# A change to a kernel

A Trainium2 kernel in Tile. Each change is traced through the code before it is run; then its result is given, and at the end why.

## The inputs

From the reference program:

~~~python
D_MODEL = 1024
BATCH = 1
SEQ = 512
DEPTH = 2
GRID_W = 64
CTX_LEN = 256
N_EVEN = (DEPTH + 1) // 2
N_ODD = DEPTH // 2
S5_WIDTH = D_MODEL // 2
S5_GROUP = 16
S5_GROUPS = S5_WIDTH // S5_GROUP
S5_STATE = 64
NA_WIDTH = D_MODEL - S5_WIDTH
NA_HEAD_DIM = 64
NA_HEADS = NA_WIDTH // NA_HEAD_DIM
NA_WIN_R = 8
NA_WIN_C = 16
IN_WIDTH = S5_WIDTH + 3 * NA_WIDTH
MIX_WIDTH = S5_WIDTH + NA_WIDTH
D_FF = 4 * D_MODEL
N_MOD = 6
EPS = 1e-6
NEG_INF = -1e30
kernel_name = 'hybrid_s5_natten_fnet_dit_trunk'
_drawn_inputs = setup_inputs
def setup_inputs(seed: int = 0) -> dict:
    key = jax.random.key(seed)
    ks = jax.random.split(key, 24)
    f32 = jnp.float32
    def nrm(k, shape, std):
        return jax.random.normal(k, shape, f32) * std
    G, P, H = S5_GROUPS, S5_STATE, S5_GROUP
    x = nrm(ks[0], (BATCH, SEQ, D_MODEL), 1.0)
    c = nrm(ks[1], (BATCH, D_MODEL), 1.0)
    ctx = nrm(ks[2], (BATCH, CTX_LEN, D_MODEL), 1.0)
    c_ctx = nrm(ks[3], (D_MODEL,), 1.0)
    w_mod = nrm(ks[4], (DEPTH, D_MODEL, N_MOD * D_MODEL), 0.5 * D_MODEL ** -0.5)
    b_mod = nrm(ks[5], (DEPTH, N_MOD * D_MODEL), 0.02)
    norm_g = 1.0 + nrm(ks[6], (DEPTH, 4, D_MODEL), 0.05)
    w_in = nrm(ks[7], (N_EVEN, D_MODEL, IN_WIDTH), D_MODEL ** -0.5)
    w_out_even = nrm(ks[8], (N_EVEN, MIX_WIDTH, D_MODEL), MIX_WIDTH ** -0.5)
    s5_lam_re = -0.5 + nrm(ks[9], (N_EVEN, 2, G, P), 0.01)
    s5_lam_im = math.pi * jnp.arange(P, dtype=f32) + nrm(ks[10], (N_EVEN, 2, G, P), 0.01)
    s5_log_dt = jax.random.uniform(ks[11], (N_EVEN, 2, G), f32, minval=math.log(1e-3), maxval=math.log(1e-1))
    s5_b_re = nrm(ks[12], (N_EVEN, 2, G, P, H), (2.0 * H) ** -0.5)
    s5_b_im = nrm(ks[13], (N_EVEN, 2, G, P, H), (2.0 * H) ** -0.5)
    s5_c_re = nrm(ks[14], (N_EVEN, 2, G, H, P), (2.0 * P) ** -0.5)
    s5_c_im = nrm(ks[15], (N_EVEN, 2, G, H, P), (2.0 * P) ** -0.5)
    s5_d = nrm(ks[16], (N_EVEN, S5_WIDTH), 1.0)
    s5_w_glu = nrm(ks[17], (N_EVEN, S5_WIDTH, S5_WIDTH), S5_WIDTH ** -0.5)
    na_rpb = nrm(ks[18], (N_EVEN, NA_HEADS, 2 * NA_WIN_R - 1, 2 * NA_WIN_C - 1), 0.1)
    w_fourier = nrm(ks[19], (N_ODD, D_MODEL, D_MODEL), D_MODEL ** -0.5)
    w_ff1 = nrm(ks[20], (DEPTH, D_MODEL, D_FF), D_MODEL ** -0.5)
    w_ff2 = nrm(ks[21], (DEPTH, D_FF, D_MODEL), D_FF ** -0.5)
    return {'x': x, 'c': c, 'ctx': ctx, 'c_ctx': c_ctx, 'w_mod': w_mod, 'b_mod': b_mod, 'norm_g': norm_g,
            'w_in': w_in, 'w_out_even': w_out_even, 's5_lam_re': s5_lam_re, 's5_lam_im': s5_lam_im,
            's5_log_dt': s5_log_dt, 's5_b_re': s5_b_re, 's5_b_im': s5_b_im, 's5_c_re': s5_c_re,
            's5_c_im': s5_c_im, 's5_d': s5_d, 's5_w_glu': s5_w_glu, 'na_rpb': na_rpb,
            'w_fourier': w_fourier, 'w_ff1': w_ff1, 'w_ff2': w_ff2}
def setup_inputs(seed=0):
    import zlib
    import numpy as np
    out = dict(_drawn_inputs(seed))
    spreads = {}
    factors = {'s5_lam_re': 8.0,
     's5_b_re': 3.148,
     's5_b_im': 3.249,
     's5_c_re': 3.163,
     's5_c_im': 3.212,
     'na_rpb': 8.0}
    for name, (base, spread) in spreads.items():
        noise = np.random.default_rng([zlib.crc32(name.encode()), seed]).standard_normal(out[name].shape)
        drawn = base * np.exp(spread * noise) if base else spread * noise
        out[name] = __import__('jax').numpy.asarray(drawn.astype(out[name].dtype))
    for name, factor in factors.items():
        out[name] = (out[name] * factor).astype(out[name].dtype)
    return out
~~~

## The kernel

This version passes the check below. Parts that the changes do not touch are left out, as marked.

~~~python
import math
from contextlib import ExitStack
import concourse.bass as bass
import concourse.tile as tile
from concourse import mybir
F32 = mybir.dt.float32
F32R = mybir.dt.float32r
U32 = mybir.dt.uint32
I32 = mybir.dt.int32
AF = mybir.ActivationFunctionType
ALU = mybir.AluOpType
AX = mybir.AxisListType
PSUM = bass.MemoryType.PSUM
DRAM = bass.MemoryType.DRAM
D = 1024
S = 512
C = 256
FF = 4096
EPS = 1e-6
MULT, ADD, SUB, MAX, MIN = ALU.mult, ALU.add, ALU.subtract, ALU.max, ALU.min
MAGIC = 12582912.0
PI_LO = 3.1415925
TURN = 4294966784.0
# ... lines 24 to 28 left out
class Weights:
    SIZE = 2056
    def __init__(self, nc, raws, pairs):
        self.nc, self.pools = nc, {"wraw": raws, "whi": pairs, "wlo": pairs}
        self.n = {"wraw": 0, "whi": 0, "wlo": 0}
    def _tile(self, dt, tag, n0, n1):
        n = self.n[tag]
        self.n[tag] += 1
        pool = self.pools[tag][n % len(self.pools[tag])]
        t = pool.tile([128, self.SIZE], dt, tag=tag, name=f"{tag}{n}", bufs=self.pools[tag].count(pool))
        return t[:, 0:n0 * n1].rearrange("p (a b) -> p a b", a=n0)
    def raw(self, src, n0, n1):
        t = self._tile(F32, "wraw", n0, n1)
        if src is not None:
            self.nc.sync.dma_start(t, src)
        return t
    def slot(self, n0, n1):
        return self._tile(F32R, "whi", n0, n1), self._tile(F32R, "wlo", n0, n1)
    def split(self, t, n0, n1, pair=None):
        hi, lo = pair or self.slot(n0, n1)
        self.nc.scalar.copy(hi, t)
        self.nc.vector.tensor_tensor(lo, t, hi.bitcast(F32), SUB)
        return hi, lo
    def pair(self, src, n0, n1, pair=None):
        return self.split(self.raw(src, n0, n1), n0, n1, pair)
    def table(self, hi_lo, n0, n1):
        parts = self.slot(n0, n1)
        for t, src in zip(parts, hi_lo):
            self.nc.gpsimd.dma_start(t, src)
        return parts
def interleave(*gens):
    live = list(gens)
    while live:
        for g in list(live):
            for _ in range(g[1]):
                try:
                    next(g[0])
                except StopIteration:
                    live.remove(g)
                    break
def chain(*gens):
    for g in gens:
        yield from g
def trunk(tc, I, out, dump=None):
    nc = tc.nc
    V, A, P, T, SY = nc.vector, nc.scalar, nc.gpsimd, nc.tensor, nc.sync
    es = ExitStack()
    def pool(name, bufs=1, side=None, space=None):
        if space is DRAM:
            return tc.tile_pool(name=name, bufs=bufs, space=space)
        kw = {} if space is None else {"space": space}
        return tc.tile_pool(name=name, bufs=bufs, side=side, reuse_waits="tile", **kw)
    def mm3(ps, lh, ll, rh, rl, start, stop):
        T.matmul(ps, lh, rh, start=start, stop=False)
        T.matmul(ps, lh, rl, start=False, stop=False)
        T.matmul(ps, ll, rh, start=False, stop=stop)
    with es:
        cst = es.enter_context(pool("cst"))
        sml = es.enter_context(pool("sml", bufs=4))
        drp = es.enter_context(pool("drp", space=DRAM))
        wp = es.enter_context(pool("wp", side="right"))
        bigp = es.enter_context(pool("bigp", side="right"))
        ps = es.enter_context(pool("ps", space=PSUM))
        W = Weights(nc, [wp, wp], [wp, wp])
        def ps_mm(nm="mm"):
            return ps.tile([128, 512], F32, tag="mm", name=nm, bufs=6)
        def ps_t(nm="pt"):
            return ps.tile([128, 512], F32, tag="pt", name=nm, bufs=2)
        def big(tag, dt, nm, n=4096):
            return bigp.tile([128, n], dt, tag=tag, name=nm)
        sx = ExitStack()
        s5 = sx.enter_context(pool("s5", side="right"))
        K0 = s5.tile([128, 234], F32, name="K0")
        SY.dma_start(K0, I["cst"])
        cT = K0[:, 0:16].rearrange("p (k c) -> p k c", c=2)
        bm1, bm0, ng = K0[:, 16:24], K0[:, 24:32], K0[:, 32:40]
        lam, ldt, sel = K0[:, 40:168].rearrange("p (c n) -> p c n", c=2), K0[:, 168:232], K0[0:4, 232:234]
        ident = cst.tile([128, 128], F32, name="ident")
        A.dma_start(ident, I["ident"])
        ones = cst.tile([128, 128], F32, name="ones")
        P.memset(ones, 1.0)
        vec = cst.tile([128, 6, 8], F32, name="vec")
        A.dma_start(vec, I["vec"])
        mhalf = cst.tile([128, 1], F32, name="mhalf")
        P.memset(mhalf, -0.5)
        quart = s5.tile([128, 1], I32, name="quart")
        P.memset(quart, 1 << 30)
        nidx = s5.tile([128, 98], I32, name="nidx")
        cs = cst.tile([128, 8, 2], F32, name="cs")
        csr = s5.tile([128, 8, 4], F32R, name="csr")
        A.activation(cs, cT, AF.Tanh, scale=0.5)
# ... lines 120 to 123 left out
        def rstd(src, junk):
            ss = sml.tile([128, 1], F32, tag="ss", name="ss")
            A.activation(junk, src, AF.Square, accum_out=ss)
            ms = sml.tile([128, 1], F32, tag="ms", name="ms")
            P.tensor_scalar(ms, ss, 1.0 / D, EPS, MULT, ADD)
            r = sml.tile([128, 1], F32, tag="rstd", name="rstd")
            P.tensor_tensor(r, ms, mhalf, ALU.pow)
            return r
        def split_to(hi, lo, src):
            A.copy(hi, src)
            V.tensor_tensor(lo, src, hi.bitcast(F32), SUB)
        def gemv_sum(p, layer, slot, bias):
            acc = p.tile([128, D], F32, tag="gacc", name="gacc", bufs=1)
# ... lines 137 to 149 left out
            return acc
        def gemv_row(p, layer, slot, dst, norm, plus):
            acc = yield from gemv_sum(p, layer, slot, True)
            SY.dma_start(dst, I["norm_g"][layer, norm:norm + 1].to_broadcast([128, D]))
            for hf in range(2):
                pg = ps_t("grow")
                cols = slice(hf * 512, hf * 512 + 512)
                T.matmul(pg, ones, acc[:, cols], start=True, stop=True)
                if plus:
                    V.scalar_tensor_tensor(dst[:, cols], pg, 1.0, dst[:, cols], ADD, MULT)
                else:
                    V.tensor_tensor(dst[:, cols], pg, dst[:, cols], MULT)
            yield
        def gemv_cols(p, layer, slot, dst, b, g):
            acc = yield from gemv_sum(p, layer, slot, False)
            pg = ps_t("gcol")
            for k in range(8):
                T.matmul(pg[:, 2 * k:2 * k + 2], acc[:, k * 128:k * 128 + 128], ones[:, 0:2], start=True, stop=True)
            if g is None:
                V.tensor_tensor(dst, pg[:, 0:16:2], vec[:, b], ADD)
            else:
                V.scalar_tensor_tensor(dst, pg[:, 0:16:2], 1.0, vec[:, b], ADD, ADD)
                V.tensor_tensor(dst, dst, vec[:, g], MULT)
            yield
# ... lines 174 to 176 left out
        XY = s5.tile([128, 2, 64, 9], F32, name="XY")
        FK = s5.tile([128, 2, 64, 8], F32, name="FK")
        Fi = s5.tile([128, 32], I32, name="Fi")
        lam8 = s5.tile([128, 32], F32, name="lam8")
        dT = s5.tile([16, 32], F32, name="dT")
        def win(i):
            return W.pair(I["w_in"][0, :, i * 256:(i + 1) * 256].rearrange("(k p) n -> p k n", p=128), 8, 256)
        def proj(dst, wh, wl, xh, xl):
            for k in range(8):
                mm3(dst, wh[:, k], wl[:, k], xh[:, k], xl[:, k], k == 0, k == 7)
# ... lines 187 to 190 left out
        def load_mod(k):
            wm = wmp.tile([128, 8, 2, 128], F32, tag="wm", name="wm")
            for s_, slot in enumerate((1, 0)):
                SY.dma_start(wm[:, :, s_], I["w_mod"][0, :, slot * D + k * 128: slot * D + (k + 1) * 128]
                             .rearrange("(k p) n -> p k n", p=128))
            return wm
        wms = {0: load_mod(0)}
        xt = []
        for t in range(6):
            src = I["xP"][t * 128:(t + 1) * 128] if t < 4 else I["ctx"][(t - 4) * 128:(t - 3) * 128]
            x_ = st1.tile([128, D], F32, name=f"xt{t}")
            (A if t % 2 else SY).dma_start(x_, src)
            xt.append(x_)
        wms[1] = load_mod(1)
        def cmul(dre, dim_, src, bre, bim, t1, t2):
            V.tensor_tensor(t1, src, bre, MULT)
            V.tensor_tensor(t2, src, bim, MULT)
            V.tensor_tensor(dre, t1[:, 0], t2[:, 1], SUB)
            V.tensor_tensor(dim_, t1[:, 1], t2[:, 0], ADD)
        with pool("s5t", side="right") as st:
            def small(nm, n=64):
                return st.tile([128, n], F32, name=nm)
            A.dma_start(dT, I["s5d"])
            A.dma_start(nidx, I["nidx"])
            xs, xn, xp = small("xs"), small("xn"), small("xp")
            def exp_small(dst, src):
                V.tensor_scalar(xs, src, 88.0, -87.0, MIN, MAX)
                V.tensor_scalar(xn, xs, 1.0 / math.log(2.0), MAGIC, MULT, ADD)
                V.tensor_scalar(xn, xn, MAGIC, None, SUB)
                V.scalar_tensor_tensor(xs, xn, -LN2A, xs, MULT, ADD)
                V.scalar_tensor_tensor(xs, xn, -LN2B, xs, MULT, ADD)
                V.tensor_scalar(xp, xs, 1.0 / 5040.0, None, MULT)
                for f in (720.0, 120.0, 24.0, 6.0, 2.0, 1.0):
                    V.scalar_tensor_tensor(xp, xp, 1.0 / f, xs, ADD, MULT)
                V.tensor_scalar(xn, xn, 8388608.0 + 127.0, None, ADD)
                V.tensor_scalar(xn.bitcast(U32), xn.bitcast(U32), 23, None, ALU.logical_shift_left)
                V.scalar_tensor_tensor(dst, xp, 1.0, xn, ADD, MULT)
# ... lines 228 to 255 left out
            pw = st.tile([128, 2, 64, 9], F32, name="pw")
# ... lines 257 to 260 left out
            t1 = st.tile([128, 2, 64, 8], F32, name="ct1")
            t2 = st.tile([128, 2, 64, 8], F32, name="ct2")
# ... lines 263 to 284 left out
            fx = st.tile([128, 2, 64], F32, name="fx")
# ... lines 286 to 293 left out
        su = drp.tile([S, 8, 98], F32, name="su")
        kd = drp.tile([8, 16, 4, 240], F32, name="kd")
        Ac = s5.tile([128, 8, 2], F32, name="Ac")
        Bc = s5.tile([128, 8, 2], F32, name="Bc")
        P.tensor_scalar(bm1, bm1, 1.0, 1.0, MULT, ADD)
        wu = [win(0), win(1)]
        for t in range(6):
            j = zp.tile([128, D], mybir.dt.bfloat16, tag="sq", name="sq", bufs=1)
            V.tensor_scalar(xt[t], xt[t], rstd(xt[t], j), None, MULT)
        pul = [ps_mm("pul") for _ in range(4)]
        def mod_cols(k):
            wm = wms.pop(k)
            wmh = wmp.tile([128, 8, 256], F32R, tag="wmh", name="wmh")
            wml = wmp.tile([128, 8, 256], F32R, tag="wml", name="wml")
# ... lines 308 to 316 left out
            gr = zp.tile([4, 256], F32, tag="gr", name="gr")
# ... lines 318 to 322 left out
        def x_cols(k):
            for i, (hi, lo, t0, n) in enumerate(((lh, ll, 0, 4), (ch, cl, 4, 2))):
                pt = ps_t("ptx")[:, 0:n * 128]
                for j in range(n):
                    T.transpose(pt[:, j * 128:j * 128 + 128], xt[t0 + j][:, k * 128:(k + 1) * 128], ident)
                z = zp.tile([128, 512], F32, tag="z", name="z")[:, 0:n * 128]
                A.activation(hi[:, k], pt, AF.Identity, bias=Bc[:, k, i:i + 1], scale=Ac[:, k, i:i + 1])
                A.activation(z, hi[:, k].bitcast(F32), AF.Identity, bias=Bc[:, k, i:i + 1], scale=-1.0)
                V.scalar_tensor_tensor(lo[:, k], pt, Ac[:, k, i:i + 1], z, MULT, ADD)
# ... lines 332 to 345 left out
        gh = gp.tile([128, 4, S], F32, name="gh")
        qT = gp.tile([128, 4, S], F32, name="qT")
        kT = gp.tile([128, 4, S], F32, name="kT")
        kcT = gp.tile([128, 4, C], F32, name="kcT")
        vl = gp.tile([128, 5, 512], F32, name="vl")
        vc = gp.tile([128, 2, 512], F32, name="vc")
        s5b = sx.enter_context(pool("s5b", side="right"))
        for mt in range(4):
            uT = s5b.tile([128, 8, 98], F32, tag=f"t{1 + mt % 2}", name="uT")
# ... lines 355 to 399 left out
        def s5_params(b):
            g0 = b * 4
            BC = s5b.tile([128, 4, 2, 4, 16], F32, tag="BC", name="BC")
            for hf in range(2):
                SY.dma_start(BC[hf * 64:hf * 64 + 64], I["s5bc"][:, b])
            R = s5b.tile([128, 2, 4, 98], I32, tag="R", name="R", bufs=2)
# ... lines 406 to 410 left out
            Q = s5b.tile([128, 2, 4, 16, 8], F32, tag="Q", name="Q")
            CA = s5b.tile([128, 2, 4, 9, 16], F32, tag="CA", name="CA", bufs=2)
            for d in range(2):
                tmp = s5b.tile([128, 576], F32, tag="qt", name="qt")[:, 0:512].rearrange("p (g h s) -> p g h s", g=4, h=16)
# ... lines 415 to 422 left out
            Qt = s5b.tile([128, 4, 2, 2, 64], F32, tag="Qt", name="Qt", bufs=2)
# ... lines 424 to 429 left out
            for d in range(2):
                tmp = s5b.tile([128, 576], F32, tag="qt", name="qt").rearrange("p (g e h) -> p g e h", g=4, e=9)
# ... lines 432 to 439 left out
            for g2 in range(2):
                kp = ps_t("kp")[0:16].rearrange("p (j d e h) -> p j d e h", j=2, d=2, e=8)
                Kh = s5b.tile([16, 2, 15, 16], F32, tag="Kh", name="Kh")
                dd = s5b.tile([16, 2, 16], F32, tag="dd", name="dd")
# ... lines 444 to 455 left out
            M = s5b.tile([128, 4, 128], F32, tag="M", name="M")
# ... lines 457 to 461 left out
        def s5_scan(b):
# ... lines 463 to 465 left out
            U = s5b.tile([128, 4, 98], F32, tag="U", name="U", bufs=2)
            SY.dma_start(U, su[g0 * 16:g0 * 16 + 64].rearrange("(g h) i j -> (h i) g j", g=4))
            dl = s5b.tile([128, 4, 66], F32, tag="dl", name="dl")
            dc = s5b.tile([128, 4, 32], F32, tag="dc", name="dc")
# ... lines 470 to 478 left out
            t1 = s5b.tile([128, 2, 4, 98], F32, tag="t1", name="t1")
            t2 = s5b.tile([128, 2, 4, 98], F32, tag="t2", name="t2")
# ... lines 481 to 484 left out
            zl = s5b.tile([128, 2, 4, 66], F32, tag="zl", name="zl")
            zc = s5b.tile([128, 2, 4, 32], F32, tag="zc", name="zc")
# ... lines 487 to 490 left out
            def scan(z, dec):
                zf, df = z.rearrange("p c g n -> p c (g n)"), dec.rearrange("p g n -> p (g n)")
                for c in range(2):
                    V.tensor_tensor_scan(zf[0:64, c], df[0:64], zf[0:64, c], 0.0, MULT, ADD)
                    V.tensor_tensor_scan(zf[64:128, c, ::-1], df[64:128, ::-1], zf[64:128, c, ::-1], 0.0, MULT, ADD)
# ... lines 496 to 500 left out
            t1 = s5b.tile([128, 2, 4, 66], F32, tag="t1", name="t1")
            t2 = s5b.tile([128, 2, 4, 66], F32, tag="t2", name="t2")
# ... lines 503 to 505 left out
            St = s5b.tile([128, 2, 4, 64], F32, tag="St", name="St")
# ... lines 507 to 516 left out
            if b % 2 == 0:
                s5_scan.y8 = s5b.tile([64, 8, 128], F32, tag="y8", name="y8")
# ... lines 519 to 529 left out
        def s5_gen():
            for b in range(8):
                yield from s5_scan(b)
                if b + 2 < 8:
                    yield from s5_params(b + 2)
# ... lines 535 to 537 left out
        wd = drp.tile([8, 5, 8, 15, 8], F32, name="wd")
# ... lines 539 to 547 left out
        wp2 = es.enter_context(pool("wp2", side="right"))
        W.pools["whi"] = W.pools["wlo"] = W.pools["wraw"] = [wp, wp, wp2]
        rowp = es.enter_context(pool("rowp", side="right"))
        def row(tag, nm):
            return rowp.tile([128, D], F32, tag=tag, name=nm)
        G1 = row("ra", "G1")
        A2, B2, A4, B4 = (rowp.tile([128, 8], F32, name=n) for n in ("A2", "B2", "A4", "B4"))
        mixx = ExitStack()
        mixp = mixx.enter_context(pool("mixp", side="right"))
        mh = mixp.tile([128, 8, S], F32R, name="mh")
        ml = mixp.tile([128, 8, S], F32R, name="ml")
        nab = mx.enter_context(pool("nab"))
        RM = big("acc", F32, "RM")
# ... lines 561 to 579 left out
        def na_gen():
# ... lines 581 to 592 left out
            def scores(i):
# ... lines 594 to 596 left out
                if h == 0:
                    sums[ct] = sml.tile([128, 8], F32, tag="sm", name="sm")
# ... lines 599 to 604 left out
                nm = sml.tile([128, 1], F32, tag="nm", name="nm")
                V.tensor_reduce(nm, sc[:, 0:w], AX.X, MAX, negate=True)
                A.activation(pes[i % 3][:, 0:w], sc[:, 0:w], AF.Exp, bias=nm, accum_out=sums[ct][:, h:h + 1])
            def turn(i):
                pt = ps_t("ptp").rearrange("p (j n) -> p j n", j=4)
                for j, (o, _, _) in enumerate(cts[i // 8][3]):
                    T.transpose(pt[:, j], pes[i % 3][:, o:o + 128], ident)
                A.copy(pTs[i % 2], pt)
            def values(i):
                ct, h = divmod(i, 8)
                if h == 0:
                    outs[ct] = ps_mm("po").rearrange("p (h d) -> p h d", h=8)
                for j, (_, kn, vv) in enumerate(cts[ct][3]):
                    T.matmul(outs[ct][:, h], pTs[i % 2][0:kn, j], vv[:, h * 64:h * 64 + 64], start=(j == 0), stop=(j == 3))
                if h == 7:
                    rs = sml.tile([128, 8], F32, tag="rs", name="rs")
                    V.reciprocal(rs, sums[ct])
                    V.tensor_tensor(ots.rearrange("p (h d) -> p h d", h=8), outs[ct],
                                    rs[:, :, None].to_broadcast([128, 8, 64]), MULT)
            def to_mix(ct):
                pt = ps_t("pto").rearrange("p (j n) -> p j n", j=4)
                for j in range(4):
                    T.transpose(pt[:, j], ots[:, j * 128:j * 128 + 128], ident)
                split_to(mh[:, 4:8, ct * 128:ct * 128 + 128], ml[:, 4:8, ct * 128:ct * 128 + 128], pt)
# ... lines 629 to 638 left out
        def glu_gen():
            gHL = big("acc", F32R, "gHL").rearrange("p (c k n) -> p c k n", c=2, k=4)
            gH, gL = gHL[:, 0], gHL[:, 1]
            for k in range(4):
                e1 = nab.tile([128, 512], F32, tag="e1", name="e1")
# ... lines 644 to 655 left out
            for m in range(4):
                pz = ps_mm("pz")
                for k in range(4):
                    mm3(pz, wh[:, k, m * 128:m * 128 + 128], wl[:, k, m * 128:m * 128 + 128], gH[:, k], gL[:, k],
                        k == 0, k == 3)
                tz = nab.tile([128, 512], F32, tag="e1", name="tz")
                A.activation(tz, pz, AF.Tanh)
                V.scalar_tensor_tensor(tz, tz, 1.0, gh[:, m], ADD, MULT)
                split_to(mh[:, m], ml[:, m], tz)
                yield
        def wout(i, pair=None):
            hf, kk = divmod(i, 2)
            return W.pair(I["w_out"][kk * 512:kk * 512 + 512, hf * 512:hf * 512 + 512]
                          .rearrange("(k p) n -> p k n", p=128), 4, 512, pair)
        wo = {}
        def side_gen():
            yield from gemv_row(nab, 0, 2, G1, 1, False)
            yield from gemv_cols(nab, 0, 4, A2, 0, 4)
            yield from gemv_cols(nab, 0, 3, B2, 1, None)
            for i in range(3):
                wo[i] = wout(i)
                yield
# ... lines 678 to 683 left out
        h = hp.tile([128, 4, D], F32, name="h")
        wkp = es.enter_context(pool("wkp"))
        def wide(nm):
            return wkp.tile([128, D], F32, tag="rt", name=nm, bufs=3)
        def residual(t, src, G):
            junk = wkp.tile([128, 512], F32, tag="z", name="sq", bufs=2).bitcast(mybir.dt.bfloat16)
            V.scalar_tensor_tensor(src, src, rstd(src, junk), G, MULT, MULT)
            V.tensor_tensor(h[:, t], h[:, t], src, ADD)
        def normed(t):
            m = wide("m")
            V.tensor_scalar(m, h[:, t], rstd(h[:, t], m), None, MULT)
            return m
        def halves(t):
            return t.rearrange("p (c n) -> p c n", c=2)[:, :, 0:2048].rearrange("p c (k n) -> p c k n", k=8)
        def to_cols(i, ns, Ac, Bc, hi, lo):
            for k0 in range(0, 8, 2):
                pt = ps_t("ptn").rearrange("p (j n) -> p j n", j=2)
                for j in range(2):
                    k = k0 + j
                    for t in range(2):
                        T.transpose(pt[:, j, t * 128:t * 128 + 128], ns[2 * i + t][:, k * 128:(k + 1) * 128], ident)
                for j in range(2):
                    k = k0 + j
                    a, b = Ac[:, k:k + 1], Bc[:, k:k + 1]
                    z = wkp.tile([128, 512], F32, tag="z", name="z", bufs=2)[:, 0:256]
                    if j:
                        V.tensor_scalar(z, pt[:, j], a, b, MULT, ADD)
                        split_to(hi[:, i, k], lo[:, i, k], z)
                    else:
                        A.activation(hi[:, i, k], pt[:, j], AF.Identity, bias=b, scale=a)
                        A.activation(z, hi[:, i, k].bitcast(F32), AF.Identity, bias=b, scale=-1.0)
                        V.scalar_tensor_tensor(lo[:, i, k], pt[:, j], a, z, MULT, ADD)
        def acc_tile(name):
            return big("acc", F32, name).rearrange("p (t d) -> p t d", t=4)
        acts = None
        def act_tile(nm):
            return acts.tile([128, 514], F32R, tag="ah", name=nm + "h", bufs=6), \
                acts.tile([128, 514], F32R, tag="al", name=nm + "l", bufs=6)
        def small_tile(dt, nm):
            return acts.tile([128, 512], dt, tag="rl", name=nm, bufs=2)
        def load1(layer, c):
            return W.pair(I["w_ff1"][layer, :, c * 256:(c + 1) * 256].rearrange("(k p) n -> p k n", p=128), 8, 256)
        def load2(layer, p_, hf):
            return W.pair(I["w_ff2"][layer, p_ * 512:(p_ + 1) * 512, hf * 512:(hf + 1) * 512]
                          .rearrange("(k p) n -> p k n", p=128), 4, 512)
        om = acc_tile("om")
        f0 = [big(t, F32R, "f0" + t, 4104) for t in ("fh", "fl")]
        wox = ExitStack()
        woe = wox.enter_context(pool("woe"))
        wo[3] = wout(3, [woe.tile([128, 4, 512], F32R, name=n) for n in ("woh", "wol")])
        def wout_mm(t, hf):
            pt = ps_mm("po")
            for k in range(8):
                wh, wl = wo[2 * hf + k // 4]
                tk = slice(t * 128, t * 128 + 128)
                mm3(pt, mh[:, k, tk], ml[:, k, tk], wh[:, k % 4], wl[:, k % 4], k == 0, k == 7)
            A.copy(om[:, t, hf * 512:hf * 512 + 512], pt)
        fh, fl = halves(f0[0]), halves(f0[1])
        ns = {}
        w1 = {}
# ... lines 744 to 757 left out
        rw = es.enter_context(pool("rw"))
        A1r = rw.tile([128, D], F32, name="A1r")
        G2 = rw.tile([128, D], F32, tag="rb", name="G2")
        G3 = row("ra", "G3")
        if dump:
            dump("h0a", h)
        def mlp(layer, fh, fl, w1, G, late, extra, done, tail):
            acc = acc_tile("facc")
            act = {}
            def ff1(f, half=None):
# ... lines 768 to 780 left out
                ah, al = act[f]
                rl = small_tile(F32, "rl")[:, 0:n1 - n0]
                A.activation(rl, pf, AF.Relu)
                A.activation(ah[:, n0:n1], rl, AF.Square)
                V.tensor_tensor(rl, rl, rl, MULT)
                V.tensor_tensor(al[:, n0:n1], rl, ah[:, n0:n1].bitcast(F32), SUB)
            def ff2(p_):
                ws = [load2(layer, p_, hf) for hf in range(2)]
# ... lines 789 to 792 left out
                for hf, t in order:
                    pt = ps_t("pff") if p_ == 7 and t else ps_mm("pff")
                    for j in range(4):
                        ah, al = act[p_ * 4 + j]
                        tk = slice(t * 128, t * 128 + 128)
                        mm3(pt, ah[:, tk], al[:, tk], ws[hf][0][:, j], ws[hf][1][:, j], j == 0, j == 3)
                    dst = acc[:, t, hf * 512:hf * 512 + 512]
                    if p_ == 0:
                        A.copy(dst, pt)
                    else:
                        V.tensor_tensor(dst, dst, pt, ADD)
                    if p_ == 7 and hf == 1:
                        residual(t, acc[:, t], G)
                        done(t)
# ... lines 807 to 820 left out
                        ff1(4 * p_ + 5 + f)
            for _ in extra:
                pass
        hd = drp.tile([S, D], F32, name="hd")
        hr = drp.tile([255, D], F32, name="hr")
        hv = hd.rearrange("(r c i) d -> c r i d", c=8, i=8)
        alt = rw.tile([1, 258], F32R, name="alt")
        zero = rw.tile([1, 512], F32R, name="zero")
        x256 = rw.tile([128, 2, 4], F32R, name="x256")
        Bq = rw.tile([128, 5], F32, name="Bq")
        fo = {}
        def tables():
            al = wkp.tile([128, 512], F32, tag="z", name="al", bufs=2)[0:1, 0:258]
            SY.dma_start(al, I["alt"])
            A.copy(alt, al)
            zf = wkp.tile([128, 512], F32, tag="z", name="zf", bufs=2)[0:1]
            P.memset(zf, 0.0)
            A.copy(zero, zf)
            fo["S"] = W.table([I["tabS"][c].rearrange("(k p) n -> p k n", p=128) for c in range(2)], 4, 514)
            fo["f"] = [big(t, F32R, "f1" + t, 4104) for t in ("fh", "fl")]
        def fold_cols(E, m):
            V.tensor_tensor(E[:, 1:512], m[:, 1:512], m[:, 1023:512:-1], ADD)
        def fold_again(E, m):
            for i, op in ((1, SUB), (0, ADD)):
                V.tensor_tensor(m[:, i * 256 + 1:i * 256 + 256], E[:, 1:256], E[:, 511:256:-1], op)
                V.tensor_tensor(m[:, i * 256:i * 256 + 1], m[:, 0:1], m[:, 512:513], op)
        def gemv_fold(p):
            acc = yield from gemv_sum(p, 1, 0, True)
            E = wide("Eb")
            fold_cols(E, acc)
            fold_again(E, acc)
            pg = ps_t("gfold")
            for e in range(4):
                T.matmul(pg[:, 2 * e:2 * e + 2], acc[:, e * 128:e * 128 + 128], ones[:, 0:2],
                         start=True, stop=True)
            A.activation(Bq[:, 0:4], pg[:, 0:8:2], AF.Copy, scale=math.sqrt(512.0))
            T.matmul(pg[0:1, 8:10], E[:, 256:257], ones[:, 0:2], start=True, stop=True)
            A.activation(Bq[0:1, 4:5], pg[0:1, 8:9], AF.Copy, scale=math.sqrt(512.0))
            yield
        def fold(t):
            for b in range(2):
                SY.dma_start(hv[2 * t + b], h[b * 64:b * 64 + 64, t])
            m = wide("m")
            V.scalar_tensor_tensor(m, h[:, t], rstd(h[:, t], m), A1r, MULT, MULT)
            eo = wide("eo").rearrange("p (c n) -> p c n", c=2)
            fold_cols(eo[:, 0], m)
            V.tensor_tensor(eo[:, 1, 1:512], m[:, 1:512], m[:, 1023:512:-1], SUB)
            fold_again(eo[:, 0], m)
            for i, op in ((2, ADD), (3, SUB)):
                V.tensor_tensor(m[:, i * 256 + 1:i * 256 + 256], eo[:, 1, 1:256], eo[:, 1, 511:256:-1], op)
            A.copy(m[:, 512:513], eo[:, 1, 256:257])
            P.memset(m[:, 768:769], 0.0)
            split_to(x256[:, 0, t:t + 1], x256[:, 1, t:t + 1], eo[:, 0, 256:257])
            cw = slice(t * 1024, t * 1024 + 1024)
            split_to(fo["f"][0][:, cw], fo["f"][1][:, cw], m)
        def stage1(t):
            Th, Tl = fo["S"]
            if t == 0:
                fo["P"] = [ps_mm("pst") for _ in range(5)]
                for p_ in fo["P"]:
                    T.matmul(p_, zero[:, 0:128], zero, start=True, stop=False)
            ps4, nq = fo["P"][0:4], fo["P"][4]
            def tr(dst, l, c0, c1):
                T.matmul(dst, l[0], Th[:, t, c0:c1], start=False, stop=False)
                T.matmul(dst, l[0], Tl[:, t, c0:c1], start=False, stop=False)
                T.matmul(dst, l[1], Th[:, t, c0:c1], start=False, stop=False)
            for e in range(8):
                l = [f[:, t * 1024 + e * 128:t * 1024 + e * 128 + 128] for f in fo["f"]]
                tr(ps4[e // 2][:, (e % 2) * 256:(e % 2) * 256 + 256], l, *((2, 258) if e < 4 else (258, 514)))
                if e < 4:
                    tr(nq[:, 264 + 2 * e:266 + 2 * e], l, 0, 2)
            tr(nq[0:1, 0:258], [x256[:, c, t:t + 1] for c in range(2)], 0, 258)
            if t == 3:
                for p_ in fo["P"]:
                    T.matmul(p_, zero[:, 0:128], zero, start=False, stop=True)
        def done0(t):
            if t > 1:
                stage1(t - 2)
            if t:
                fold(t - 1)
        mlp(0, fh, fl, w1, G2, lambda: to_cols(1, ns, A2, B2, fh, fl), chain(
            gemv_row(rw, 0, 5, G2, 3, False), gemv_row(rw, 1, 1, A1r, 0, True), gemv_fold(rw),
            gemv_row(rw, 1, 2, G3, 1, False), gemv_cols(rw, 1, 4, A4, 2, 5), gemv_cols(rw, 1, 3, B4, 3, None)),
            done0, tables)
        if dump:
            dump("h0b", h)
        fold(3)
        SY.dma_start(hr.rearrange("t (o d) -> o t d", o=2), hd[257:512].rearrange("t (o d) -> o t d", o=2)[:, ::-1])
        stage1(2)
        stage1(3)
        WF = I["w_fourier"]
        wq = {}
        def stack3(src, o, hs, ls):
            n = src.shape[1]
            f = wkp.tile([128, 512], F32, tag="z", name="s3", bufs=2)
            P.memset(f[0:65], 0.0)
            rh = small_tile(F32R, "rh")[0:1, 0:n]
            A.copy(rh, src)
            for r in hs:
                A.copy(f[r:r + 1, 0:n], rh.bitcast(F32))
            for r in ls:
                V.tensor_tensor(f[r:r + 1, 0:n], src, rh.bitcast(F32), SUB)
            A.copy(o, f[0:65, 0:n])
        def mapw(q, pair=None):
            cols = slice(q * 256, q * 256 + 256)
            t = W.raw(None, 8, 256)
            wr, wv = t[:, 0:4], t[:, 4:8]
            for o in range(2):
                SY.dma_start(wr[:, 2 * o:2 * o + 2], WF[o:512:2, cols].rearrange("(k p) n -> p k n", p=128))
            SY.dma_start(wv[1:128, 0], I["wfr"][1:255:2, cols])
            SY.dma_start(wv[:, 1], I["wfr"][255:511:2, cols])
            SY.dma_start(wv[:, 2:4], I["wfr"][0:511:2, cols].rearrange("(k p) n -> p k n", p=128))
            P.memset(wv[0:1, 0], 0.0)
            hi, lo = pair or W.slot(8, 256)
            ws = wide("ws").rearrange("p (k n) -> p k n", k=4)
            V.tensor_tensor(ws, wr, wv, ADD)
            split_to(hi[:, 0:4], lo[:, 0:4], ws)
            V.tensor_tensor(wr, wr, wv, SUB)
            P.memset(wr[0:1, 0], 0.0)
            split_to(hi[:, 4:8], lo[:, 4:8], wr)
            w5 = small_tile(F32, "w5")[0:1, 0:256]
            SY.dma_start(w5, WF[512:513, cols])
            wn = rw.tile([65, 256], F32R, tag="wn", name="wn", bufs=4)
            stack3(w5, wn, (0, 64), (32,))
            wq[q] = hi, lo, wn
        fo["D"] = W.table([I["tabD"][c].rearrange("(k p) n -> p k n", p=128) for c in range(2)], 2, 1026)
        mapw(0)
        ps4, nq = fo["P"][0:4], fo["P"][4]
        PE_ = [f[:, 0:1032].rearrange("p (e n) -> p e n", e=4) for f in fo["f"]]
        PS_ = [f[:, 1032:2056].rearrange("p (e n) -> p e n", e=4) for f in fo["f"]]
        for i in range(2):
            pe = ps4[i].rearrange("p (e n) -> p e n", e=2)
            V.tensor_tensor(pe[:, :, 0], pe[:, :, 0], Bq[:, 2 * i:2 * i + 2], ADD)
            split_to(PE_[0][:, 2 * i:2 * i + 2, 2:258], PE_[1][:, 2 * i:2 * i + 2, 2:258], pe)
        split_to(PE_[0][:, :, 0:2], PE_[1][:, :, 0:2], nq[:, 264:272].rearrange("p (e n) -> p e n", e=4))
        V.tensor_tensor(nq[0:1, 2:3], nq[0:1, 2:3], Bq[0:1, 4:5], ADD)
        p2 = [a[0:1, 0:258] for a in act_tile("p2")]
        split_to(p2[0], p2[1], nq[0:1, 0:258])
        for i in range(2):
            split_to(PS_[0][:, 2 * i:2 * i + 2], PS_[1][:, 2 * i:2 * i + 2],
                     ps4[2 + i].rearrange("p (e n) -> p e n", e=2))
        mapw(1, [f[:, 2056:4104].rearrange("p (k n) -> p k n", k=8) for f in fo["f"]])
        Th, Tl = fo["D"]
        def feat(dst, X, e0, c0, n, row):
            for k in range(2):
                mm3(dst, Th[:, k, c0:c0 + n], Tl[:, k, c0:c0 + n], X[0][:, e0 + k], X[1][:, e0 + k],
                    k == 0, k == 1 and not row)
            if row:
                T.matmul(dst, alt[:, c0:c0 + n], p2[0], start=False, stop=False)
                T.matmul(dst, alt[:, c0:c0 + n], p2[1], start=False, stop=True)
        AB = []
        for m_ in range(4):
            ah, al = act_tile("ab")
            even, c = m_ < 2, (m_ % 2) * 128
            pa = ps_mm("pa")[:, 0:258]
            feat(pa, PE_, 0 if even else 2, c if even else 258 + c, 128, even)
            split_to(ah[:, 0:258], al[:, 0:258], pa)
            pa = ps_mm("pa")[:, 0:256]
            feat(pa, PS_, 2 if even else 0, (770 if even else 514) + c, 128, False)
            split_to(ah[:, 258:514], al[:, 258:514], pa)
            AB.append((ah, al))
        pn = ps_mm("pn")[0:1, 0:258]
        feat(pn, PE_, 0, 256, 1, True)
        ny = rw.tile([65, 258], F32R, name="ny")
        stack3(pn, ny, (0, 32), (64,))
        mapw(2)
        mapw(3)
        SY.dma_start(h[:, 0], hd[0:128])
        SY.dma_start(h[0:1, 1], hd[256:257])
        SY.dma_start(h[1:128, 1], hr[0:127])
        SY.dma_start(h[:, 2], hd[128:256])
        SY.dma_start(h[:, 3], hr[127:255])
        oa = acc_tile("oa")
        def stage3(q, j):
            hi, lo, wn = wq[q]
            cols = slice(q * 256, q * 256 + 256)
            ka = slice(2 + j * 128, 130 + j * 128)
            kb = slice(258 + j * 128, 386 + j * 128)
            def cospart(dst, ks):
                for m_ in range(4):
                    mm3(dst, AB[m_][0][:, ks], AB[m_][1][:, ks], hi[:, m_], lo[:, m_], m_ == 0, False)
                T.matmul(dst, ny[:, ks], wn, start=False, stop=True)
            pq = ps_mm("pq")
            for m_ in range(4):
                mm3(pq[:, 0:256], AB[m_][0][:, kb], AB[m_][1][:, kb], hi[:, 4 + m_], lo[:, 4 + m_], m_ == 0, m_ == 3)
            qs = wkp.tile([128, 512], F32, tag="z", name="qs", bufs=2)[:, 0:256]
            A.copy(qs, pq[:, 0:256])
            pp = ps_mm("pp")
            cospart(pp[:, 0:256], ka)
            V.scalar_tensor_tensor(oa[:, 2 * j, cols], qs, -1.0, pp[:, 0:256], MULT, ADD)
            V.tensor_tensor(oa[:, 2 * j + 1, cols], qs, pp[:, 0:256], ADD)
            if j == 0:
                p2 = ps_mm("p2")[0:2, 0:256]
                cospart(p2, slice(0, 2))
                A.copy(oa[0:1, 1, cols], p2[0:1])
        fh, fl = halves(fo["f"][0]), halves(fo["f"][1])
        ns, w1 = {}, {}
        for q in range(4):
            stage3(q, 0)
        for q in range(4):
            stage3(q, 1)
            if q == 0:
# ... lines 1023 to 1027 left out
        residual(2, oa[:, 2], G3)
        to_cols(0, ns, A4, B4, fh, fl)
        residual(3, oa[:, 3], G3)
        for t in range(2, 4):
# ... lines 1032 to 1034 left out
        def put(t):
            SY.dma_start(out[t * 128:t * 128 + 128], h[:, t])
        G4 = rw.tile([128, D], F32, tag="rb", name="G4")
        mlp(1, fh, fl, w1, G4, lambda: to_cols(1, ns, A4, B4, fh, fl), gemv_row(rw, 1, 5, G4, 3, False), put, lambda: None)
def prepare(i):
    import numpy as np
# ... lines 1041 to 1047 left out
    a["w_in"] = f(i["w_in"])
    a["ident"] = np.eye(128, dtype=np.float32)
    k0 = np.zeros((128, 234), np.float32)
    k0[:, 0:16] = np.stack([i["c"][0], i["c_ctx"]], -1).reshape(8, 128, 2).transpose(1, 0, 2).reshape(128, 16)
    k0[:, 16:24] = i["b_mod"][0, D:2 * D].reshape(8, 128).T
    k0[:, 24:32] = i["b_mod"][0, 0:D].reshape(8, 128).T
    k0[:, 32:40] = i["norm_g"][0, 0].reshape(8, 128).T
    k0[:, 40:104] = np.tile(i["s5_lam_re"][0].reshape(64, 64).T, (2, 1))
    k0[:, 104:168] = np.tile(i["s5_lam_im"][0].reshape(64, 64).T, (2, 1))
    k0[:, 168:232] = i["s5_log_dt"][0].reshape(1, 64)
    k0[0:4, 232:234] = np.tile(np.eye(2), (2, 1))
    a["cst"] = k0
    vec = [i["b_mod"][l, sl * D:(sl + 1) * D] for l, sl in ((0, 4), (0, 3), (1, 4), (1, 3))]
    vec += [i["norm_g"][0, 2], i["norm_g"][1, 2]]
    a["vec"] = f(np.stack(vec).reshape(6, 8, 128).transpose(2, 0, 1))
    bc = np.stack([i["s5_b_re"][0], i["s5_b_im"][0],
                   i["s5_c_re"][0].transpose(0, 1, 3, 2), i["s5_c_im"][0].transpose(0, 1, 3, 2)])
    a["s5bc"] = f(bc.reshape(4, 2, 8, 4, 64, 16).transpose(4, 2, 0, 1, 3, 5))
# ... lines 1066 to 1072 left out
    ck = (8 * (np.arange(4)[:, None, None] - 1) + np.arange(8)[None, None]) + np.zeros((4, 8, 8), int)
    mk = np.zeros((128, 3, 256), np.float32)
    for v, ct in enumerate((0, 1, 3)):
        q, k = cq.reshape(-1, 1) + 16 * ct, ck.reshape(1, -1) + 16 * ct
        c0 = np.clip(q - 8, 0, 48)
        mk[:, v] = np.where((k >= c0) & (k < c0 + 16), 0.0, -1e30)
    a["mask"] = mk.reshape(128, 3, 4, 64)
    a["w_glu"] = f(i["s5_w_glu"][0])
    a["w_out"] = f(i["w_out_even"][0])
    d, i2 = np.arange(256), np.arange(257)
    def two_parts(t):
        t = t.astype(np.float32)
        m, e = np.frexp(t)
        hi = np.ldexp(np.rint(m * 4096.0) / 4096.0, e).astype(np.float32)
        return np.stack([hi, t - hi])
    def angle(p, q, n):
        return 2 * np.pi * ((p[:, None] * q[None]) % n) / n
    even, odd = 2 * np.arange(256), 2 * np.arange(256) + 1
    td = np.zeros((256, 1026))
    td[:, 0:257] = np.cos(angle(d, 2 * i2, 1024))
    td[:, 258:514] = np.cos(angle(d, odd, 1024))
    td[:, 514:770] = np.sin(angle(np.where(d == 0, 256, d), odd, 1024))
    td[:, 770:1026] = np.sin(angle(d, even, 1024))
    a["tabD"] = two_parts(td / 32.0)
    t = np.arange(512).reshape(8, 8, 8).transpose(1, 0, 2).reshape(-1)
    ts = np.zeros((512, 514))
    ts[:, 0] = np.cos(np.pi * t)
    ts[:, 2:258] = np.cos(angle(t, d, 512))
    ts[:, 258:514] = np.sin(angle(t, d, 512))
    a["tabS"] = two_parts(ts / np.sqrt(512.0))
    al = np.zeros((1, 258), np.float32)
    al[0, 0:257] = (1.0 - 2.0 * (i2 % 2)) / 32.0
    a["alt"] = al
    a["wfr"] = f(i["w_fourier"][0][:512:-1])
    a["w_fourier"] = f(i["w_fourier"][0])
    a["w_ff1"] = f(i["w_ff1"])
    a["w_ff2"] = f(i["w_ff2"])
    a["s5d"] = f(i["s5_d"][0].reshape(32, 16).T)
    return a
def kernel(**inputs):
    import numpy as np
    import concourse.bacc as bacc
    from concourse.bass_utils import run_bass_kernel_spmd
    arrays = prepare({k: np.asarray(v) for k, v in inputs.items()})
    nc = bacc.Bacc("TRN2", target_bir_lowering=False, num_devices=1)
    aps = {k: nc.dram_tensor(k, v.shape, mybir.dt.from_np(v.dtype), kind="ExternalInput").ap()
           for k, v in arrays.items()}
    out = nc.dram_tensor("out", (S, D), F32, kind="ExternalOutput").ap()
    with tile.TileContext(nc, schedule_with_timeline_sim=True) as tc:
        trunk(tc, aps, out)
    r = run_bass_kernel_spmd(nc, [arrays], core_ids=[0])
    o = r.results[0]["out"]
    res = np.empty((1, S, D), np.float32)
    res[0, 0:128] = o[0:128]
    res[0, 256] = o[128]
    res[0, 385:512] = o[129:256][::-1]
    res[0, 128:256] = o[256:384]
    res[0, 257:385] = o[384:512][::-1]
    return res
~~~

## The check

Each version is built for the chip and then run in the instruction-level simulator with its race detector on. The run must end, and the outputs must be finite and agree with the reference within bounds. A version can fail by a data race, a semaphore race, a deadlock, NaN or inf, wrong values, a read of memory that it has not written, or a refusal by the build. The simulator fills memory that was never written with NaN and refuses most reads of bytes that still belong to an earlier tile. Tile gives a tile its slot at its first write; tiles of one tag take their slots in the order in which the code first writes them, while other ready work may be reordered; a deadlock over slots is found when the kernel is built.

## Change 1, to the kernel above

~~~diff
--- before.py
+++ after.py
@@ -51,11 +51,6 @@
         return hi, lo
     def pair(self, src, n0, n1, pair=None):
         return self.split(self.raw(src, n0, n1), n0, n1, pair)
-    def table(self, hi_lo, n0, n1):
-        parts = self.slot(n0, n1)
-        for t, src in zip(parts, hi_lo):
-            self.nc.gpsimd.dma_start(t, src)
-        return parts
 def interleave(*gens):
     live = list(gens)
     while live:
@@ -824,20 +819,15 @@
         hd = drp.tile([S, D], F32, name="hd")
         hr = drp.tile([255, D], F32, name="hr")
         hv = hd.rearrange("(r c i) d -> c r i d", c=8, i=8)
-        alt = rw.tile([1, 258], F32R, name="alt")
-        zero = rw.tile([1, 512], F32R, name="zero")
-        x256 = rw.tile([128, 2, 4], F32R, name="x256")
+        alt = rw.tile([1, 258], F32, name="alt")
+        zero = rw.tile([1, 512], F32, name="zero")
+        x256 = rw.tile([128, 4], F32, name="x256")
         Bq = rw.tile([128, 5], F32, name="Bq")
         fo = {}
         def tables():
-            al = wkp.tile([128, 512], F32, tag="z", name="al", bufs=2)[0:1, 0:258]
-            SY.dma_start(al, I["alt"])
-            A.copy(alt, al)
-            zf = wkp.tile([128, 512], F32, tag="z", name="zf", bufs=2)[0:1]
-            P.memset(zf, 0.0)
-            A.copy(zero, zf)
-            fo["S"] = W.table([I["tabS"][c].rearrange("(k p) n -> p k n", p=128) for c in range(2)], 4, 514)
-            fo["f"] = [big(t, F32R, "f1" + t, 4104) for t in ("fh", "fl")]
+            SY.dma_start(alt, I["alt"])
+            P.memset(zero, 0.0)
+            fo["S"] = W.raw(I["tabS"].rearrange("(k p) n -> p k n", p=128), 4, 514)
         def fold_cols(E, m):
             V.tensor_tensor(E[:, 1:512], m[:, 1:512], m[:, 1023:512:-1], ADD)
         def fold_again(E, m):
@@ -870,26 +860,23 @@
                 V.tensor_tensor(m[:, i * 256 + 1:i * 256 + 256], eo[:, 1, 1:256], eo[:, 1, 511:256:-1], op)
             A.copy(m[:, 512:513], eo[:, 1, 256:257])
             P.memset(m[:, 768:769], 0.0)
-            split_to(x256[:, 0, t:t + 1], x256[:, 1, t:t + 1], eo[:, 0, 256:257])
-            cw = slice(t * 1024, t * 1024 + 1024)
-            split_to(fo["f"][0][:, cw], fo["f"][1][:, cw], m)
+            A.copy(x256[:, t:t + 1], eo[:, 0, 256:257])
+            fo[t] = m
         def stage1(t):
-            Th, Tl = fo["S"]
+            TS, m = fo["S"], fo.pop(t)
             if t == 0:
                 fo["P"] = [ps_mm("pst") for _ in range(5)]
                 for p_ in fo["P"]:
                     T.matmul(p_, zero[:, 0:128], zero, start=True, stop=False)
             ps4, nq = fo["P"][0:4], fo["P"][4]
             def tr(dst, l, c0, c1):
-                T.matmul(dst, l[0], Th[:, t, c0:c1], start=False, stop=False)
-                T.matmul(dst, l[0], Tl[:, t, c0:c1], start=False, stop=False)
-                T.matmul(dst, l[1], Th[:, t, c0:c1], start=False, stop=False)
+                T.matmul(dst, l, TS[:, t, c0:c1], start=False, stop=False)
             for e in range(8):
-                l = [f[:, t * 1024 + e * 128:t * 1024 + e * 128 + 128] for f in fo["f"]]
+                l = m[:, e * 128:e * 128 + 128]
                 tr(ps4[e // 2][:, (e % 2) * 256:(e % 2) * 256 + 256], l, *((2, 258) if e < 4 else (258, 514)))
                 if e < 4:
                     tr(nq[:, 264 + 2 * e:266 + 2 * e], l, 0, 2)
-            tr(nq[0:1, 0:258], [x256[:, c, t:t + 1] for c in range(2)], 0, 258)
+            tr(nq[0:1, 0:258], x256[:, t:t + 1], 0, 258)
             if t == 3:
                 for p_ in fo["P"]:
                     T.matmul(p_, zero[:, 0:128], zero, start=False, stop=True)
@@ -943,31 +930,28 @@
             wn = rw.tile([65, 256], F32R, tag="wn", name="wn", bufs=4)
             stack3(w5, wn, (0, 64), (32,))
             wq[q] = hi, lo, wn
-        fo["D"] = W.table([I["tabD"][c].rearrange("(k p) n -> p k n", p=128) for c in range(2)], 2, 1026)
+        TD = W.raw(I["tabD"].rearrange("(k p) n -> p k n", p=128), 2, 1026)
         mapw(0)
         ps4, nq = fo["P"][0:4], fo["P"][4]
-        PE_ = [f[:, 0:1032].rearrange("p (e n) -> p e n", e=4) for f in fo["f"]]
-        PS_ = [f[:, 1032:2056].rearrange("p (e n) -> p e n", e=4) for f in fo["f"]]
+        Pq = big("fh", F32, "Pq", 4104)
+        PE_ = Pq[:, 0:1032].rearrange("p (e n) -> p e n", e=4)
+        PS_ = Pq[:, 1032:2056].rearrange("p (e n) -> p e n", e=4)
         for i in range(2):
             pe = ps4[i].rearrange("p (e n) -> p e n", e=2)
             V.tensor_tensor(pe[:, :, 0], pe[:, :, 0], Bq[:, 2 * i:2 * i + 2], ADD)
-            split_to(PE_[0][:, 2 * i:2 * i + 2, 2:258], PE_[1][:, 2 * i:2 * i + 2, 2:258], pe)
-        split_to(PE_[0][:, :, 0:2], PE_[1][:, :, 0:2], nq[:, 264:272].rearrange("p (e n) -> p e n", e=4))
+            A.copy(PE_[:, 2 * i:2 * i + 2, 2:258], pe)
+        V.tensor_copy(PE_[:, :, 0:2], nq[:, 264:272].rearrange("p (e n) -> p e n", e=4))
         V.tensor_tensor(nq[0:1, 2:3], nq[0:1, 2:3], Bq[0:1, 4:5], ADD)
-        p2 = [a[0:1, 0:258] for a in act_tile("p2")]
-        split_to(p2[0], p2[1], nq[0:1, 0:258])
+        p2 = wkp.tile([128, 512], F32, tag="z", name="p2", bufs=2)[0:1, 0:258]
+        V.tensor_copy(p2, nq[0:1, 0:258])
         for i in range(2):
-            split_to(PS_[0][:, 2 * i:2 * i + 2], PS_[1][:, 2 * i:2 * i + 2],
-                     ps4[2 + i].rearrange("p (e n) -> p e n", e=2))
-        mapw(1, [f[:, 2056:4104].rearrange("p (k n) -> p k n", k=8) for f in fo["f"]])
-        Th, Tl = fo["D"]
+            A.copy(PS_[:, 2 * i:2 * i + 2], ps4[2 + i].rearrange("p (e n) -> p e n", e=2))
+        mapw(1)
         def feat(dst, X, e0, c0, n, row):
             for k in range(2):
-                mm3(dst, Th[:, k, c0:c0 + n], Tl[:, k, c0:c0 + n], X[0][:, e0 + k], X[1][:, e0 + k],
-                    k == 0, k == 1 and not row)
+                T.matmul(dst, TD[:, k, c0:c0 + n], X[:, e0 + k], start=(k == 0), stop=(k == 1 and not row))
             if row:
-                T.matmul(dst, alt[:, c0:c0 + n], p2[0], start=False, stop=False)
-                T.matmul(dst, alt[:, c0:c0 + n], p2[1], start=False, stop=True)
+                T.matmul(dst, alt[:, c0:c0 + n], p2, start=False, stop=True)
         AB = []
         for m_ in range(4):
             ah, al = act_tile("ab")
@@ -1013,7 +997,7 @@
                 p2 = ps_mm("p2")[0:2, 0:256]
                 cospart(p2, slice(0, 2))
                 A.copy(oa[0:1, 1, cols], p2[0:1])
-        fh, fl = halves(fo["f"][0]), halves(fo["f"][1])
+        fh, fl = (halves(big(t, F32R, "f1" + t, 4104)) for t in ("fh", "fl"))
         ns, w1 = {}, {}
         for q in range(4):
             stage3(q, 0)
@@ -1080,11 +1064,6 @@
     a["w_glu"] = f(i["s5_w_glu"][0])
     a["w_out"] = f(i["w_out_even"][0])
     d, i2 = np.arange(256), np.arange(257)
-    def two_parts(t):
-        t = t.astype(np.float32)
-        m, e = np.frexp(t)
-        hi = np.ldexp(np.rint(m * 4096.0) / 4096.0, e).astype(np.float32)
-        return np.stack([hi, t - hi])
     def angle(p, q, n):
         return 2 * np.pi * ((p[:, None] * q[None]) % n) / n
     even, odd = 2 * np.arange(256), 2 * np.arange(256) + 1
@@ -1093,13 +1072,13 @@
     td[:, 258:514] = np.cos(angle(d, odd, 1024))
     td[:, 514:770] = np.sin(angle(np.where(d == 0, 256, d), odd, 1024))
     td[:, 770:1026] = np.sin(angle(d, even, 1024))
-    a["tabD"] = two_parts(td / 32.0)
+    a["tabD"] = (td / 32.0).astype(np.float32)
     t = np.arange(512).reshape(8, 8, 8).transpose(1, 0, 2).reshape(-1)
     ts = np.zeros((512, 514))
     ts[:, 0] = np.cos(np.pi * t)
     ts[:, 2:258] = np.cos(angle(t, d, 512))
     ts[:, 258:514] = np.sin(angle(t, d, 512))
-    a["tabS"] = two_parts(ts / np.sqrt(512.0))
+    a["tabS"] = (ts / np.sqrt(512.0)).astype(np.float32)
     al = np.zeros((1, 258), np.float32)
     al[0, 0:257] = (1.0 - 2.0 * (i2 % 2)) / 32.0
     a["alt"] = al
~~~

### Trace

1. The diff in order.
- `Weights.table` is deleted.
- `alt` and `zero` become F32, and `x256` becomes F32 [128, 4].
- `tables()` loads `fo["S"]` with `W.raw` (tag wraw, 4 x 514 = 2056) and no longer takes the big tiles `f1fh`/`f1fl`.
- `fold` keeps `m` (tag rt, 3 slots) in `fo[t]`, with no hi/lo split.
- `stage1` pops `m` and issues one F32 matmul where three stood.
- `fo["D"]` becomes `TD = W.raw(...)`, 2 x 1026 = 2052.
- `Pq` takes big tag fh, and `PE_`/`PS_` are F32 views of it.
- `p2` moves to tag z.
- `mapw(1, [...])` becomes `mapw(1)`, so its pair comes from tags whi/wlo.
- `feat` issues one F32 matmul per k. New fh/fl tiles are taken before the loops of `stage3`.
- The host tables lose their two-part form.

2. Operands of the new matmuls. `T.matmul(dst, l, TS[:, t, c0:c1], ...)` has F32 on both sides, as `T.matmul(pg, ones, acc[:, cols], ...)` has. `zero[:, 0:128]` against `zero` gives [128, 512] F32, exactly one 2 KiB bank. The widest feat output is [128, 258]. In `feat`, `TD`, `Pq`, `alt` and `p2` are all F32. `ny` and `wn` remain F32R and meet each other. No mixed pair arises.

3. Accumulation bits. The `zero` matmul with start=True covers all 128 partitions and 512 columns of each of the five banks, writing zeros and setting the bits. Every `tr` has start=False and adds. The Trainium skill's PSUM page says that a matmul without `first_mm` adds where the bit is set, so sharing `nq` between columns 0:258 and 264:272 is sound.

4. Does `m` survive until `stage1`? `done0(1)` folds 0. `done0(2)` runs `stage1(0)`, then fold 1. `done0(3)` runs `stage1(1)`, then fold 2. After the mlp come fold(3), `stage1(2)` and `stage1(3)`. The rt order at the end is m2, eo2, m3, eo3 over 3 slots. eo3 needs a slot of m2 or eo2. eo2's readers all lie in fold(2). Even if m2's slot is the one taken, `stage1(2)` reads m2 and `x256[:, 2:3]`, neither of which waits on eo3. No cycle is found here.

5. Who writes what `stage1` reads? In `m`, columns 0 to 511 come from `fold_again`, 512 from `A.copy(m[:, 512:513], ...)`, 513 to 767 and 769 to 1023 from the loop over (2, 3), and 768 from the memset. All 1024 are covered. `x256[:, t:t+1]` is written in each fold.

6. The wraw slots. The list is `[wp, wp, wp2]`, so three slots. Where `tail` is called inside mlp is partly left out. The earlier form held a whi slot over the same span, so the raw tile likely meets the same number of later loads as the whi tile did. After `stage1(3)` come TD, mapw(0) and mapw(1), then mapw(2) three places after TD. TD's last reader is `feat(pn, PE_, ...)`, written before mapw(2) and not needing mapw(2). The raw side closes.

7. The z tag, 2 slots. `p2` is followed by the `f` of mapw(1), then the `f` of `stack3(pn, ...)`. The third needs either slot back. The first `f` ends inside mapw(1), and `p2` ends with pn's feat, which precedes that stack3. It closes.

8. The whi/wlo slots. `W.pools["whi"] = W.pools["wlo"] = W.pools["wraw"] = [wp, wp, wp2]`, with bufs = `count(pool)`: two in wp, one in wp2, three pairs in all. Before the change, mapw(0), mapw(2) and mapw(3) took slots, and mapw(1) lived in `fo["f"]` columns 2056:4104. `fo["D"]` took a fourth slot but died at the last feat. After it, mapw(0), (1), (2) and (3) all call `W.slot(8, 256)`. When does the first of the four die?

9. Each pair is kept in `wq[q]`. `stage3(q, j)` reads `hi[:, 4 + m_]` and `hi[:, m_]` for both j. The loops are `for q in range(4): stage3(q, 0)` and then `for q in range(4): stage3(q, 1)`. So wq[0]'s last reader is `stage3(0, 1)`, and wq[1]'s and wq[2]'s come later still. With counter n at mapw(0), mapw(3) has n+3 and hence the same pool entry. If n % 3 is 2, that is wp2's only slot, held by wq[0]. If n % 3 is 0, wp holds wq[0] and wq[1]. If it is 1, wp holds wq[0] and wq[2]. In every case wq[3]'s hi cannot be written before `stage3(0, 1)` or a later call ends.

10. Could the scheduler run `stage3(0, 1)` early, before `stage3(3, 0)`? Its first tile is `pq = ps_mm("pq")`, tag mm. Tiles of one tag are first written in code order, and `stage3(3, 0)` also takes its `pq` from mm, earlier. That `pq`'s first write is a matmul reading `hi[:, 4]` of wq[3]. So:
- wq[3] hi waits for the release of wq[0] (or a later pair);
- that needs `stage3(0, 1)`;
- its `pq` follows the first write of `stage3(3, 0)`'s `pq`;
- that matmul waits for wq[3] hi.

The six mm slots do not help, since the order of first writes binds, not the count. The cycle holds for all three values of n % 3. No printed line enlarges whi or wlo after the `[wp, wp, wp2]` assignment.

11. The remaining places. `Pq` in tag fh waits for the layer-0 fh, whose last readers lie inside mlp. The new fh waits for the feats and fl for layer 0; both come earlier. Columns 0:2 of `PE_` are written from `nq[:, 264:272]` and 2:258 from `pe`, so 1032 columns are covered. `PS_` covers 1024.

12. Weighing. The precision, coverage, rt, z and wraw questions close. Four long-lived weight pairs on three slots do not, on any schedule. The forecast is a slot deadlock around mapw(3), found when the kernel is built.

Verdict before the run: it deadlocks (chance of passing: 4 in 100).

### Result

The version deadlocked.

~~~text
DeadlockException: Deadlock detected!
Tile wraw89_7548 (needed by I-7549, InstDMACopy from kernel.py::43) is waiting for a slot of tag 'wraw' of pool 'wp2' (bufs=1); all of that tag's slots are held by wraw86_6770.
Tile whi47_6777 (needed by I-6781, InstTensorCopy from kernel.py::128) is waiting for a slot of tag 'whi' of pool 'wp2' (bufs=1); all of that tag's slots are held by whi44_6619.
Tile whi48_7023 (needed by I-7025, InstTensorCopy from kernel.py::49) is waiting for a slot of tag 'whi' of pool 'wp' (bufs=2); all of that tag's slots are held by whi45_6658, whi46_6749.
Tile wraw90_7586 (needed by I-7587, InstDMACopy from kernel.py::43) is waiting for a slot of tag 'wraw' of pool 'wp' (bufs=2); all of that tag's slots are held by wraw87_7021, wraw88_7358.
If the tiles on a line above must be live at the same time, raise bufs= for their tag or give some of them another tag.
  line 1100, in kernel: with tile.TileContext(nc, schedule_with_timeline_sim=True) as tc:
~~~

## Trying a fix

Steps 8 to 10 found this: whi47, wanted at line 128, is mapw(3)'s hi; whi44, whi45 and whi46 belong to mapw(0), mapw(1) and mapw(2). The whi48 and wraw waits follow. mapw(1) needs storage outside whi/wlo; tag fl is free there.

~~~diff
--- before.py
+++ after.py
@@ -947,5 +947,6 @@
         for i in range(2):
             A.copy(PS_[:, 2 * i:2 * i + 2], ps4[2 + i].rearrange("p (e n) -> p e n", e=2))
-        mapw(1)
+        wf = big("fl", F32R, "wf", 4104)
+        mapw(1, [wf[:, c * 2048:c * 2048 + 2048].rearrange("p (k n) -> p k n", k=8) for c in range(2)])
         def feat(dst, X, e0, c0, n, row):
             for k in range(2):
~~~

Three pairs then meet three slots, and the next load reuses mapw(0)'s. Two parts of 2048 columns fill 4096 of fl's 4104, adding no space. The later f1fl waits for stage3(1, 1); its first printed writer, to_cols(0, ...), stands after both loops, so no cycle should arise. Layer 0's fl is finished inside mlp. A value error or race hidden by the deadlock, or a left-out line, remains the main risk. Chance of passing: 88 in 100.

The patched version passed the check.

The patched version passed, in the simulator and not on a chip. This confirms that moving one pair into `fl` cures the cycle, with all F32 matmuls kept. `f1fl` now waits for `wf`'s last reader, `stage3(1, 1)`, even for columns 0:2048. The try's "Layer 0's fl is finished inside mlp" rests partly on left-out lines, so it is likely.

## Why change 1 failed

The rule comes from the stated check: first writes of one tag follow code order, and a tile needs a free slot at its first write. A fourth pair can therefore get one of three slots only if the last readers of an earlier pair can run before the fourth is first read. Here they cannot: the order of first writes in `mm` keeps `stage3(0, 1)` and all later calls behind `stage3(3, 0)`, which reads the fourth pair. The counts come from the code's pool list.

Before the change, `mapw(1)` wrote into columns 2056:4104 of the big tiles. The other long-lived slot user, `fo["D"]`, died at the last `feat`, ahead of the `stage3` loops.

On a chip. The build stops while the instructions are being ordered, so no program exists and nothing reaches a chip.

The trace in hindsight. Steps 8 to 10 decided it and hold. The message settles the modulus that step 9 left open: it is the case "If n % 3 is 2, that is wp2's only slot, held by wq[0]". Step 6 leaned on partly left-out lines about where `tail` runs, and nothing in the verdict depended on it. The wraw tiles in the message do not contradict it, since they are likely later than `TD`. The run showed no second fault; the patched version keeps the F32 matmuls, `Pq` and `p2` unchanged.

To carry over. When a change moves a long-lived tile from its own buffer into a rotating tag, count the tiles of that tag alive until their last reader against its slots. Then check whether the order of first writes in another tag, here mm, stops that reader from running early.
